# A change to a kernel

A Trainium2 kernel in raw Bass. Each change is traced through the code before it is run; then its result is given, and at the end why.

## The inputs

From the reference program:

~~~python
D_MODEL = 1024
BATCH = 1
SEQ = 512
DEPTH = 1
DEC_BATCH = 8
DEC_SEQ = 1
PAST_LEN = 2048
PAGE_SIZE = 128
NSA_HEADS = 8
NSA_KV_HEADS = 2
NSA_HD = 64
NSA_GROUP = NSA_HEADS // NSA_KV_HEADS
NSA_SCALE = NSA_HD ** -0.5
CMP_BLOCK = 32
CMP_STRIDE = 16
CMP_HID = 128
SEL_BLOCK = 64
SEL_TOP = 16
WINDOW = 512
SEL_Q_BLOCK = 64
WIN_Q_BLOCK = 128
FORCE_SCORE = 1e9
GDN_HEADS = 4
GDN_DK = 128
GDN_DV = 128
CONV_W = 4
GDN_CHUNK = 64
MEM_TOKENS = 256
MEM_HEADS = 4
MEM_HD = 128
MEM_SCALE = MEM_HD ** -0.5
D_FF = 4 * D_MODEL
ROPE_THETA = 10000.0
EPS = 1e-6
Q_NSA = NSA_HEADS * NSA_HD
KV_NSA = NSA_KV_HEADS * NSA_HD
GDN_QK = GDN_HEADS * GDN_DK
GDN_V = GDN_HEADS * GDN_DV
CONV_DIM = 2 * GDN_QK + GDN_V
MEM_Q = MEM_HEADS * MEM_HD
N_BRANCH = 3
IN_SPLITS = (Q_NSA, 6 * KV_NSA, 3 * NSA_HEADS, CONV_DIM, GDN_HEADS, GDN_HEADS, GDN_V, MEM_Q, N_BRANCH * D_MODEL)
IN_DIM = sum(IN_SPLITS)
kernel_name = 'hybrid_nsa_gdn_memory_decoder_step'
~~~

The reference program's inputs, by name, type and shape:

~~~text
x_prompt: float32 [1, 512, 1024]
x_sample: float32 [8, 1, 1024]
cache_cmp_kv: float32 [160, 128, 2, 2, 64]
cache_sel_kv: float32 [160, 128, 2, 2, 64]
cache_win_kv: float32 [8, 512, 2, 2, 64]
state_gdn: float32 [8, 4, 128, 128]
state_gdn_conv: float32 [8, 3, 1536]
cache_mem_kv: float32 [8, 256, 2, 4, 128]
page_table: int32 [8, 16]
mem_prompt: float32 [1, 256, 1024]
g_mix: float32 [1024]
w_in: float32 [1024, 6944]
nsa_q_norm: float32 [64]
nsa_k_norm: float32 [3, 64]
cmp_pe: float32 [2, 32, 64]
cmp_w1: float32 [2, 2048, 128]
cmp_w2: float32 [2, 128, 64]
gdn_conv_w: float32 [4, 1536]
gdn_A_log: float32 [4]
gdn_dt_bias: float32 [4]
gdn_o_norm: float32 [128]
g_mem: float32 [1024]
w_mem_kv: float32 [1024, 1024]
mem_q_norm: float32 [128]
mem_k_norm: float32 [128]
w_br_nsa: float32 [512, 1024]
w_br_gdn: float32 [512, 1024]
w_br_mem: float32 [512, 1024]
w_out: float32 [1024, 1024]
g_ffn: float32 [1024]
w_ff1: float32 [1024, 4096]
w_ff2: float32 [4096, 1024]
~~~

## The kernel

This version passes the check below. Parts that the changes do not touch are left out, as marked.

~~~python
from contextlib import ExitStack
import numpy as np
import concourse.bass as bass
from concourse import mybir
F32 = mybir.dt.float32
I32 = mybir.dt.int32
F32R = mybir.dt.float32r
ALU = mybir.AluOpType
ACT = mybir.ActivationFunctionType
AX = mybir.AxisListType.X
P = 128
DM = 1024
SEQ = 512
NB = 8
NT = SEQ + NB
TT = SEQ // P
HALF = NT // 2
WCOLS = 256
WM = WCOLS // P
# ... lines 20 to 23 left out
NH, NG, HD = 8, 2, 64
HPG = NH // NG
CB, CS = 32, 16
NCMP = PAST // CS - 1
PCMP = SEQ // CS - 1
NSEL = PAST // 64 + 1
WIN = 512
GH, GD = 4, 128
MT, MH, MD = 256, 4, 128
CONV = 3 * GH * GD
CC = CONV // P
DFF = 4 * DM
# ... lines 36 to 38 left out
C_Q, C_KV, C_GN, C_GDN, C_B, C_A, C_Z, C_QM, C_GB, C_END = (
# ... lines 40 to 43 left out
def tok_col(c):
    return c if c < C_GDN else c - (C_B - C_GDN)
def rows(t):
    return P if t < TT else NB
def shape_constants():
# ... lines 49 to 64 left out
    half = HD // 2
# ... lines 66 to 72 left out
    same = (r[:, None] // 32 == r[None, :] // 32) & (h[:, None] // HPG == h[None, :] // HPG) & (h[:, None] < NH) & (h[None, :] < NH)
# ... lines 74 to 80 left out
    return np.concatenate([np.asarray(v, np.float32) for v in parts.values()], 1), at
class Count:
    def __init__(self, sem):
        self.sem, self.n = sem, 0
    def inc(self, ins, k=1):
        ins.then_inc(self.sem, k)
        self.n += k
        return self.n
class Chain(Count):
    def __init__(self, sem, eng):
        super().__init__(sem)
        self.eng = eng
    def step(self, ins):
        self.inc(ins)
        self.eng.wait_ge(self.sem, self.n)
class Steps:
    def __init__(self, sem, names):
        self.sem, self.names, self.n = sem, names, 0
    def done(self, ins, name, t):
        assert self.names[self.n % len(self.names)] == name and self.n // len(self.names) == t, (name, t, self.n)
        ins.then_inc(self.sem, 1)
        self.n += 1
# ... lines 103 to 108 stand in the diff
        self.stack = ExitStack()
        self.const_dram, self.const_at = CONST
    def sb(self, name, shape):
        n, at = -(-int(np.prod(shape[1:])) // 8) * 8, 0
        for a, b in sorted(self.taken.values()):
            if at + n <= a:
                break
            at = max(at, b)
        assert at + n <= self.words and name not in self.taken, (name, at, n, self.taken)
        self.taken[name] = (at, at + n)
        return self.view(name, shape, F32)
    def view(self, name, shape, dtype):
        self.tensors += 1
        t = self.nc.alloc_sbuf_tensor_at(f"{name}_{self.tensors}", shape, dtype, offset=self.base + 4 * self.taken[name][0])
        return t[tuple(slice(0, n) for n in shape)]
    def sbr(self, name, shape):
        if name not in self.taken:
            self.sb(name, shape)
        return self.view(name, shape, F32R)
    def free(self, *names):
        for n in names:
# ... lines 130 to 135 stand in the diff
            if k == name:
                return self.vecs[:, c:c + n]
            c += n
    def C(self, name, a=None, b=None):
        off, n = self.const_at[name]
        a, b = a or 0, n if b is None else b
        return self.consts[:, off + a:off + b]
    def build(self):
        nc = self.nc
        with self.stack:
            self.base = -(-nc.sbuf_base // 32) * 32
# ... lines 147 to 152 stand in the diff
            self.w_loaded = [self.sem(f"w_loaded{i}") for i in range(2)]
            self.w_high, self.w_split = self.sem("w_high"), self.sem("w_split")
            self.x_split = Count(self.sem("x_split"))
            self.issued, self.splits, self.loaded_at = 0, 0, []
            self.acc = self.sem("acc")
            self.units = 0
            self.tile_end = []
            self.tiles = 0
            self.vecs = self.sb("vecs", [P, sum(n for _, n in VECS)])
            self.vecs_loaded = self.sem("vecs_loaded")
# ... lines 163 to 168 stand in the diff
        self.wh = [self.sbr(f"wh{i}", [P, KC, WCOLS]) for i in range(2)]
        self.wl = [self.sbr(f"wl{i}", [P, KC, WCOLS]) for i in range(2)]
    def weight_free(self):
        self.free(*(f"{n}{i}" for n in ("wt", "wh", "wl") for i in range(2)))
    def load_tile(self, sp, srcs, chunks=KC):
# ... lines 174 to 180 left out
        self.loaded_at.append((self.loaded_at[n - 2] if n >= 2 else 0) + 16 * len(srcs))
        self.issued += 1
    def high_low(self, dve, x, high, low, high_sem, high_count):
        dve.tensor_copy(high, x).then_inc(high_sem, 1)
        dve.wait_ge(high_sem, high_count)
        return dve.tensor_tensor(low, x, high.bitcast(F32), ALU.subtract)
# ... lines 187 to 201 left out
        ins = self.high_low(dve, x, high, low, self.x_split.sem, self.x_split.n)
# ... lines 203 to 210 left out
        self.w1 = self.sb("w1", [P, 2, CB // 2, P])
        self.w2 = self.sb("w2", [P, 2, HD])
    def stage_compress(self):
        nc, I, ps = self.nc, self.I, self.ps
        self.hbias = self.sb("hbias", [P, 2])
# ... lines 216 to 218 left out
        self.vc = self.sb("vc", [P, NB, P])
        NCH, J, NP = PAGE // CS, CS // 2, NB * PAGES
# ... lines 221 to 223 left out
        XT = [self.sb(f"XT{i}", [P, 2, J, NG, NP]) for i in range(4)]
        HK = [self.sb(f"HK{i}", [P, NG, NP]) for i in range(2)]
        HV = self.sb("HV", [P, NG, NB, NCH, PAGES])
        S = self.sem
        vec_loaded, const_loaded, w1_loaded, pt_loaded = S("vec_loaded"), S("const_loaded"), S("w1_loaded"), S("pt_loaded")
        chunk_in = [S("chunk_in0"), S("chunk_in1")]
        turned, kept = S("k_turned"), [S("k_kept0"), S("k_kept1")]
        gains_turned, gains, bias_sum, bias = S("gains_turned"), S("gains_kept"), S("bias_sum"), S("bias")
# ... lines 232 to 237 left out
        with nc.Block() as block:
            @block.sync
            def _(sp):
                sp.dma_start(pt[:, :], I["page_table"].rearrange("a (b x) -> (a b) x", x=1)).then_inc(pt_loaded, 16)
                sp.dma_start(self.consts[:, :], self.const_dram).then_inc(const_loaded, 16)
                for n in range(2):
                    self.load_tile(sp, [I["w_mem_kv"][:, WCOLS * n:WCOLS * n + WCOLS]])
            @block.gpsimd
            def _(pool):
                pool.wait_ge(numbered, 1)
                for c in range(NCH):
                    if c >= 2:
                        pool.wait_ge(turned, BANKS * (c - 1))
                    pool.indirect_dma_start(
                        out=raw[c % 2].rearrange("p t v n -> p (t v n)"), out_offset=None, in_=rows_of[:, :],
                        in_offset=bass.IndirectOffsetOnAxis(ap=at8[:, :], axis=0), element_offset=c * CS * 2 * P).then_inc(chunk_in[c % 2], 16)
# ... lines 254 to 329 left out
            def _(act):
# ... lines 331 to 350 left out
                for c in range(NCH):
                    for v in range(2):
# ... lines 353 to 358 left out
                        dst = HV[:, :, :, c, :] if v else HK[c % 2].rearrange("p g (b q) -> p g b q", b=NB)
                        act.activation(dst, ps[:, 4 + v, 0:NG * NP].rearrange("p (g b q) -> p g b q", g=NG, b=NB), ACT.Gelu_apprx_tanh,
                                       bias=self.hbias[:, v:v + 1]).then_inc(gelu, 1)
# ... lines 362 to 384 left out
        nc, I, ps = self.nc, self.I, self.ps
# ... lines 386 to 397 left out
            def _(sp):
                sp.dma_start(x_tok[:, 0:TT, :], I["x_prompt"][0].rearrange("(t p) d -> p t d", p=P)).then_inc(x_loaded[0], 16)
                sp.dma_start(x_tok[0:NB, TT, :], I["x_sample"][:, 0, :]).then_inc(x_loaded[1], 16)
                sp.dma_start(mem_tok[:, :, :], I["mem_prompt"][0].rearrange("(t p) d -> p t d", p=P)).then_inc(x_loaded[2], 16)
            @block.scalar
            def _(act):
                self.norm_act(act, srcs, {0: (x_loaded[0], 16), 4: (x_loaded[1], 16), 5: (x_loaded[2], 16)})
            @block.tensor
            def _(pe):
                self.norm_pe(pe, srcs)
            @block.vector
            def _(dve):
                self.norm_dve(dve, srcs, [[x[:, :, t * P:t * P + rows(t)] for x in (self.uH, self.uL)] for t in range(TT + 1)]
                              + [[x[:, :, t * P:(t + 1) * P] for x in (self.memH, self.memL)] for t in range(2)])
# ... lines 412 to 421 left out
        for i, (src, R, _, _) in enumerate(srcs):
# ... lines 423 to 432 left out
        n, ps = self.n, self.ps
# ... lines 434 to 455 left out
        n, ps = self.n, self.ps
        for i, (_, R, _, _) in enumerate(srcs):
# ... lines 458 to 466 left out
    def dense(self, tag, tiles, units, loads, before=None):
        nc, ps = self.nc, self.ps
        acc, u0, kept = self.acc, self.units, [self.sem(tag + "_kept0"), self.sem(tag + "_kept1")]
# ... lines 470 to 474 left out
            def _(sp):
                for srcs in loads:
                    self.load_tile(sp, srcs)
# ... lines 478 to 490 left out
            def _(act):
                for u, (_, _, _, R, N, dst) in enumerate(units):
                    if u % 2 == 0:
                        act.wait_ge(acc, u0 + u + 1)
                        act.copy(dst, ps[0:R, u % 4, 0:N]).then_inc(kept[0], 1)
# ... lines 496 to 510 left out
        I = self.I
        self.mem_kv = self.sb("mem_kv", [P, 2, 2 * MH * MD])
        self.proj = self.sb("proj", [P, TT + 1, TOKCOLS])
        units = []
# ... lines 515 to 538 left out
        self.dense("proj", tiles, units, tiles[2:])
        self.free("memT", "memH")
        self.weight_free()
    def stage_qk(self):
        nc, I, O, ps, proj = self.nc, self.I, self.O, self.ps, self.proj
        NK = 3 * NG
        self.qT = self.sb("qT", [P, 4, NT])
        self.kT = self.sb("kT", [P, 2 * NG, NT])
        self.qmT = self.sb("qmT", [P, MH, NT])
        self.kmT = self.sb("kmT", [P, MH, MT])
# ... lines 549 to 557 left out
        squared, summed, roots, chain = self.sem("c_squared"), self.sem("c_summed"), self.sem("c_roots"), self.sem("c_chain")
        turned, kept, stored, moved, zeroed = (self.sem("c_" + x) for x in ("turned", "kept", "stored", "moved", "zeroed"))
# ... lines 560 to 567 left out
        with nc.Block() as block:
            @block.gpsimd
            def _(pool):
                pool.memset(self.qblk[:, :, :], 0.0).then_inc(zeroed, 1)
                pool.memset(self.qmpad[:, :, :, :], 0.0).then_inc(zeroed, 1)
                pool.memset(qbd[:, :, :], 0.0).then_inc(zeroed, 1)
                pool.tensor_tensor(self.uT[:, :, :], self.uL.bitcast(F32), self.uH.bitcast(F32), ALU.add).then_inc(joined, 1)
                pool.wait_ge(joined, 1)
            @block.vector
            def _(dve):
                ch = Chain(chain, dve)
                ch.step(dve.memset(ss[:, :, :], 1.0))
                for i in range(TT + 3):
                    dve.wait_ge(squared, 3 * (i + 1) if i <= TT else 3 * (TT + 1) + i - TT)
                    R = rows(i) if i <= TT else P
# ... lines 583 to 603 left out
                for t in range(TT + 1):
                    R, H = rows(t), HD // 2
# ... lines 606 to 632 left out
            ident, banks = self.C("ident"), []
            for t in range(2):
                banks.append(([self.mem_kv[:, t, h * P:(h + 1) * P] for h in range(4)], P, self.kmT[:, :, t * P:(t + 1) * P], ready["mem", t]))
            for t in range(TT + 1):
                R = rows(t)
# ... lines 638 to 658 left out
            def _(act):
                for i in range(TT + 3):
# ... lines 661 to 665 left out
                    if i <= TT:
                        R = rows(i)
# ... lines 668 to 688 left out
                act.wait_ge(kept, NBK)
                act.copy(self.qmpad.rearrange("p b h c -> p b (h c)")[:, :, 0:P:33], self.qmT[:, :, SEQ:NT].rearrange("p h b -> p b h")).then_inc(kept, 1)
            @block.sync
            def _(sp):
                for v in range(2):
                    for h in range(2):
                        sp.dma_start(self.w1[:, v, 8 * h:8 * h + 8, :], I["cmp_w1"].rearrange("v (m p) f -> v p m f", p=P)[v, :, 8 * h:8 * h + 8]).then_inc(w_loaded, 16)
                sp.dma_start(self.w2[:, :, :], I["cmp_w2"].rearrange("v f d -> f v d")).then_inc(w_loaded, 16)
                for i in range(2):
                    sp.dma_start(self.vnew[:, i], proj[0:NB, TT, C_KV + 256 * (i + 1) + P:C_KV + 256 * (i + 2)]).then_inc(moved, 16)
                sp.dma_start(O["s_win"][:, 0:WIN - 1], I["cache_win_kv"][:, 1:WIN]).then_inc(stored, 16)
                sp.wait_ge(chain, ready["mem", 1])
                sp.dma_start(O["p_mem"][0].rearrange("(t p) v h d -> p t (v h d)", p=P), self.mem_kv[:, :, :]).then_inc(stored, 16)
                sp.wait_ge(chain, ready[TT])
                for i, name in enumerate(("cmp", "sel", "win")):
                    c = C_KV + 256 * i
                    sp.dma_start(O["p_" + name][0].rearrange("(t p) v g d -> p t (v g d)", p=P), proj[:, 0:TT, c:c + 256]).then_inc(stored, 16)
                    sp.dma_start(O["s_" + name][:, WIN - 1 if name == "win" else 0].rearrange("b v g d -> b (v g d)"), proj[0:NB, TT, c:c + 256]).then_inc(stored, 16)
                sp.wait_ge(stored, 16 * 8)
                sp.wait_ge(moved, 32)
        self.free("sq", "ropetmp", "qbd", "ssq", "uH")
    def stage_prompt_attention(self):
        assert SEQ // 64 <= 16 and SEQ <= WIN
        nc, I, ps, proj = self.nc, self.I, self.ps, self.proj
        self.pt = self.sb("pt", [1, NB * PAGES]).bitcast(I32)
        self.slots = {j: self.sb(f"slot{j}", [P, PAGES * 256]) for j in (0, 2)}
        self.pt_loaded, self.filled = self.sem("e_pt"), [self.sem(f"e_slot{j}") for j in range(4)]
        XT, HT = self.sb("XT", [P, 4, SEQ // 2]), self.sb("HT", [P, 2, 2, PCMP])
        kc = self.sb("kcp", [P, NG, 32])
        vc = self.sb("vcp", [32, P])
# ... lines 719 to 752 stand in the diff
                sp.dma_start(self.pt[:, :], I["page_table"].rearrange("(a b) p -> a (b p)", a=1)).then_inc(self.pt_loaded, 16)
                sp.wait_ge(self.pt_loaded, 16)
                for j in (0, 2):
                    self.load_pages(sp, j, j)
            @block.gpsimd
# ... lines 758 to 829 stand in the diff
                        scores(u + 1)
                    if u < NU:
# ... lines 832 to 876 stand in the diff
                        bank = ps[g * HD:(g + 1) * HD, q, :].rearrange("p (c v t e) -> p c v t e", c=2, v=2, e=2)
                        for e in range(2):
# ... lines 879 to 933 stand in the diff
        with eng.Fori(0, PAGES) as p:
            page = eng.value_load(self.pt[0:1, bass.ds(p + b * PAGES, 1)], min_val=0, max_val=pool_kv.shape[0] - 1)
            eng.dma_start(dst[:, bass.ds(p, 1)], pool_kv[bass.ds(page, 1)].rearrange("a r c -> r a c")).then_inc(self.filled[j], 16)
    def stage_sample_attention(self):
        nc, I, O, ps, proj = self.nc, self.I, self.O, self.ps, self.proj
        ident = self.C("ident")
# ... lines 940 to 942 left out
        KT = [self.sb(f"KT{i}", [P, PAST]) for i in range(2)]
# ... lines 944 to 946 left out
        pc, PTc = self.sb("pc", [P, NCMP]), self.sb("PTc", [P, P])
        imp = self.sb("imp", [P, 4, NSEL])
        bias = self.sb("bias", [P, R4, NSEL])
# ... lines 950 to 956 left out
        NTL = {"sel": PAGES, "win": WIN // P, "mem": MT // P}
# ... lines 958 to 960 left out
        for br, _ in jobs:
            base.append(base[-1] + 4 * KU[br] + PU[br])
        loads = []
        at = [0] * 4
        for br, _ in jobs:
            at = [a + 16 * (PAGES if br == "sel" else 1) for a in at]
            loads.append(list(at))
        S = self.sem
        filled, slot_free = self.filled, S("e_slot_free")
        e_s, e_max, e_exp, e_pt, e_ptk, e_imp, e_o, chain = (S("e1_" + x) for x in ("s", "max", "exp", "pt", "ptk", "imp", "o", "chain"))
        turned, kept, s_done, s_read, nmax, p_ready, o_ready, o_read = (S("e_turned"), [S("e_kept0"), S("e_kept1")], S("e_scores"), S("e_sread"),
# ... lines 972 to 987 left out
        with nc.Block() as block:
# ... lines 989 to 1004 left out
            def _(pool):
                for n in range(len(jobs)):
                    for j in (1, 3):
                        load(pool, n, j)
            @block.tensor
            def _(pe):
# ... lines 1011 to 1030 left out
                for n, (br, r) in enumerate(jobs):
                    T = NTL[br]
# ... lines 1033 to 1079 left out
            def keep_keys(eng, copy, k, n):
                br, r = jobs[n]
                u = base[n]
                for j in range(4):
                    for i in range(KU[br]):
                        if u % 2 == k:
# ... lines 1086 to 1089 left out
                            if br == "mem":
                                dst = KT[j % 2][:, 0:MH * MT].rearrange("p (h t) -> p h t", h=MH)[:, :, i * P:(i + 1) * P]
                                src = src.rearrange("p (h t) -> p h t", h=MH)
                            else:
                                dst = KT[j % 2][:, i * 512:(i + 1) * 512]
# ... lines 1095 to 1194 left out
        I = self.I
# ... lines 1196 to 1199 left out
        tiles, units = [], []
# ... lines 1201 to 1208 left out
        nc, I, O, ps, proj, graw = self.nc, self.I, self.O, self.ps, self.proj, self.graw
        ident = self.C("ident")
# ... lines 1211 to 1216 left out
        S = self.sem
        buf_in, turned, kept, convd, silu, gates, gact, stored, zeroed = (S("f_" + x) for x in ("buf", "turned", "kept", "conv", "silu", "g", "gact", "stored", "zero"))
        chain = S("f_chain")
# ... lines 1220 to 1223 left out
            def _(sp):
                sp.dma_start(buf[:, :], I["state_gdn_conv"].rearrange("b j c -> (b j) c")).then_inc(buf_in, 16)
                sp.dma_start(O["s_conv"][:, 0:2], I["state_gdn_conv"][:, 1:3]).then_inc(stored, 16)
                sp.wait_ge(kept, 6)
                sp.dma_start(O["p_conv"][0], newc[0:3, :]).then_inc(stored, 16)
                sp.dma_start(O["s_conv"][:, 2], newc[3:3 + NB, :]).then_inc(stored, 16)
                sp.wait_ge(stored, 48)
# ... lines 1231 to 1311 left out
        nc, I, O, ps, proj = self.nc, self.I, self.O, self.ps, self.proj
        ident, cT = self.C("ident"), self.cT
# ... lines 1314 to 1317 left out
        X, XT = [B["X0"], B["X1"]], [B["XT0"], B["XT1"]]
        sc = self.sb("g_sc", [P, 12, GH])
        DEC, DL, LAST, ED, EDL, EL, RQ, RK, RQE, RKB, RKBE, RKD = range(12)
        so = self.sb("g_so", [P, GH])
        S = self.sem
        L = 7
# ... lines 1324 to 1329 left out
        bank = lambda b: ps[:, b, :].rearrange("p (h d) -> p h d", h=GH)
# ... lines 1331 to 1334 left out
            def _(sp):
                v.wait(sp, "state", TT - 1)
                sp.dma_start(O["p_state"][0].rearrange("h k v -> k h v"), B["state"][:, :, :]).then_inc(stored, 16)
                sp.wait_ge(stored, 16)
# ... lines 1339 to 1436 left out
                    v.done(dve.tensor_tensor(sc[:, DL, :], sc[:, LAST, :], sc[:, DEC, :], ALU.subtract), "sc", t)
# ... lines 1438 to 1501 left out
        nc, I, O, ps, proj = self.nc, self.I, self.O, self.ps, self.proj
        ident, cT = self.C("ident"), self.cT
# ... lines 1504 to 1508 left out
        pairs = self.sb("s_pairs", [P, HB, 2])
# ... lines 1510 to 1518 left out
        S = self.sem
# ... lines 1520 to 1526 left out
            def _(sp):
                for h in range(GH):
                    sp.dma_start(S0[:, h], I["state_gdn"][:, h].rearrange("b k v -> k b v")).then_inc(s_in, 16)
                for srcs, chunks in self.merge_tiles()[0:2]:
                    self.load_tile(sp, srcs, chunks)
                for h in range(GH):
                    v.wait(sp, f"add{2 * h + 1}", 0)
                    sp.dma_start(O["s_state"][:, h].rearrange("b k v -> k b v"), S0[:, h]).then_inc(stored, 16)
                sp.wait_ge(stored, 64)
# ... lines 1536 to 1590 left out
                v.done(dve.tensor_copy(pairs[:, :, 1], qkn[:, 0:HB]), "pairs", 0)
# ... lines 1592 to 1625 left out
        I, tiles = self.I, []
        for br, w in enumerate((I["w_br_nsa"], I["w_br_gdn"], I["w_br_mem"])):
# ... lines 1628 to 1636 left out
        nc, ps, proj = self.nc, self.ps, self.proj
        ident = self.C("ident")
        self.oH, self.oL = oH, oL = self.sbr("oH", [P, 3, 4, NT]), self.sbr("oL", [P, 3, 4, NT])
        turned, oH_kept, oL_kept = (self.sem("t_" + x) for x in ("turned", "oH_kept", "oL_kept"))
# ... lines 1641 to 1644 left out
            def _(pe):
                for i in range(NO):
                    br, t = i // (TT + 1), i % (TT + 1)
                    if i >= 8:
                        pe.wait_ge(oL_kept, i - 7)
                    for c in range(4):
                        ins = pe.transpose(ps[:, i % 8, c * P:c * P + rows(t)], proj[0:rows(t), t, cols[br] + c * P:cols[br] + (c + 1) * P],
                                           ident[0:rows(t), 0:rows(t)])
                    ins.then_inc(turned, 1)
            @block.vector
            def _(dve):
                for i in range(NO):
                    br, t = i // (TT + 1), i % (TT + 1)
                    dve.wait_ge(turned, i + 1)
                    cut = lambda x: x[:, br, :, t * P:t * P + rows(t)]
                    src = ps[:, i % 8, :].rearrange("p (c t) -> p c t", c=4)[:, :, 0:rows(t)]
                    self.high_low(dve, src, cut(oH), cut(oL), oH_kept, i + 1).then_inc(oL_kept, 1)
                dve.wait_ge(oL_kept, NO)
        self.free("proj")
    def stage_merge(self):
        nc, ps, oH, oL = self.nc, self.ps, self.oH, self.oL
# ... lines 1666 to 1670 left out
        S = self.sem
# ... lines 1672 to 1674 left out
        NU, PAIRS = len(U), len(tiles) // 2
# ... lines 1676 to 1682 left out
            def _(sp):
                for srcs, chunks in tiles[2:]:
                    self.load_tile(sp, srcs, chunks)
                for srcs in self.out_tiles()[0:2]:
                    self.load_tile(sp, srcs)
# ... lines 1688 to 1704 left out
            def _(act):
                for q in range(PAIRS):
                    for i, (m, tok) in enumerate(U):
                        u = q * NU + i
                        act.wait_ge(acc, u0 + 2 * q * NU + i + 1)
                        if q:
                            act.wait_ge(taken, u - NU + 1)
                        act.activation(sig[:, m, tok], ps[:, u % 4, 0:HALF], ACT.Sigmoid).then_inc(gated, 1)
# ... lines 1713 to 1741 left out
        nc, I, ps = self.nc, self.I, self.ps
# ... lines 1743 to 1756 left out
            def _(sp):
                sp.dma_start(h[:, 0:TT, :], I["x_prompt"][0].rearrange("(t p) d -> p t d", p=P)).then_inc(x_in, 16)
                sp.dma_start(h[0:NB, TT, :], I["x_sample"][:, 0, :]).then_inc(x_in_sample, 16)
                for srcs in tiles[2:]:
                    self.load_tile(sp, srcs)
                for n in range(2):
                    self.load_tile(sp, [I["w_ff1"][:, WCOLS * n:WCOLS * (n + 1)]])
# ... lines 1764 to 1775 left out
            def _(act):
                self.norm_act(act, srcs, {t: (h_ready, UN * (len(tiles) - 1) + t + 1) for t in range(UN)})
# ... lines 1778 to 1794 left out
        nc, I, O, ps, h = self.nc, self.I, self.O, self.ps, self.h
# ... lines 1796 to 1798 left out
        relu, squared, high, low, summed, copied, turned, added, stored, zeroed = (
            self.sem("ff_" + x) for x in ("relu", "squared", "high", "low", "summed", "copied", "turned", "added", "stored", "zeroed"))
        acc, u0, first = self.acc, self.units, self.tiles
        U, QUARTERS, HT = self.tile_units(), DFF // DM, DM // WCOLS
        NU, QT = len(U), 2 * HT
# ... lines 1804 to 1861 left out
            def _(act):
                with act.Fori(0, QUARTERS) as q:
                    for k in range(QU):
                        act.wait_ge(acc, q * (2 * QU) + (u0 + k + 1))
                        act.activation(positive[:, k % 4, :], ps[:, k % 4, 0:HALF], ACT.Relu).then_inc(relu, 1)
# ... lines 1867 to 1919 left out
    arrays, ins = {}, {}
# ... lines 1921 to 1924 left out
        ins[name] = nc.dram_tensor("in_" + name, a.shape, mybir.dt.from_np(a.dtype), kind="ExternalInput").ap()
# ... lines 1926 to 1931 left out
~~~

## The check

Each version is built for the chip and then run in the instruction-level simulator with its race detector on. The run must end, and the outputs must be finite and agree with the reference within bounds. A version can fail by a data race, a semaphore race, a deadlock, NaN or inf, wrong values, a read of memory that it has not written, or a refusal by the build. The simulator fills memory that was never written with NaN and refuses most reads of bytes that still belong to an earlier tile.

## Change 1, to the kernel above

~~~diff
--- before.py
+++ after.py
@@ -103,6 +103,14 @@
     def wait(self, eng, name, t):
         if t >= 0:
             eng.wait_ge(self.sem, t * len(self.names) + self.names.index(name) + 1)
+def by_key(*programs):
+    live = [[next(x), n, x] for n, x in enumerate(programs)]
+    while live:
+        low = min(live, key=lambda x: x[:2])
+        try:
+            low[0] = next(low[2])
+        except StopIteration:
+            live.remove(low)
 class Kernel:
     def __init__(self, nc, I, O, CONST):
         self.nc, self.I, self.O = nc, I, O
@@ -130,6 +138,15 @@
             del self.taken[n]
     def sem(self, name):
         return self.stack.enter_context(self.nc.semaphore(name))
+    def retire(self):
+        if self.local:
+            self.nc.clear_and_free_semaphores(self.local)
+            self.nc.all_engine_barrier()
+            self.local = []
+    def local_sem(self, name):
+        s = self.nc.alloc_semaphore(name=name)
+        self.local.append(s)
+        return s
     def V(self, name):
         c = 0
         for k, n in VECS:
@@ -147,6 +164,7 @@
             self.words = (nc.sbuf_usable_end - self.base) // 4
             self.tensors = 0
             self.taken = {}
+            self.local = []
             self.ps = self.stack.enter_context(nc.psum_tensor("ps", [P, 8, 512], F32))
             self.consts = self.sb("consts", [P, sum(n for _, n in self.const_at.values())])
             self.gcol = self.sb("gcol", [P, 104])
@@ -163,6 +181,7 @@
             stages = self.stages()
             for s in stages:
                 s()
+                self.retire()
     def weight_setup(self):
         if "wt0" not in self.taken:
             self.wt = [self.sb(f"wt{i}", [P, KC, WCOLS]) for i in range(2)]
@@ -719,34 +738,28 @@
         self.gate = self.sb("gate", [P, TT + 1, 3 * NH])
         sc, cs = self.sb("sc", [P, NH, 32]), self.sb("cs", [P, 2, NH])
         PTc = self.sb("PTc", [32, NH, P])
-        Pb, PTb = [self.sb(f"Pb{i}", [P, SEQ]) for i in range(2)], [self.sb(f"PTb{i}", [P, SEQ]) for i in range(2)]
-        nm, rs, rg = self.sb("nm", [P, 2]), self.sb("rs", [P, 4]), self.sb("rg", [P, 2])
-        S = self.sem
+        Pm, PTm = self.sb("Pm", [P, 2, MT]), self.sb("PTm", [P, 2, MT])
+        mm, ms, mr = self.sb("mm", [P, 2]), self.sb("ms", [P, 4]), self.sb("mr", [P, 2])
+        Pb = [self.sb(f"Pb{i}", [P, 2, SEQ]) for i in range(2)]
+        PTb = self.view("w1", [P, 2, 2, SEQ], F32)
+        PTb = [PTb[:, i] for i in range(2)]
+        nm, rs, rg = self.sb("nm", [P, 2, 2]), self.sb("rs", [P, 4, 2]), self.sb("rg", [P, 2, 2])
+        S = self.local_sem
         w_loaded = self.w1_loaded
         turned, kept, gelu, small_ready, small_kept = (S("d_" + x) for x in ("turned", "kept", "gelu", "small", "smallkept"))
         gates, zeroed = S("d_gates"), S("d_zeroed")
-        c_s, c_max, c_exp, c_p, c_t, c_tk, c_o, c_chain = (S("dc_" + x) for x in ("s", "max", "exp", "p", "t", "tk", "o", "chain"))
+        c_s, c_max, c_exp, c_p, c_t, c_tk, c_o, c_done, c_chain = (S("dc_" + x) for x in ("s", "max", "exp", "p", "t", "tk", "o", "done", "chain"))
+        m_s, m_max, m_p, m_t, m_tk, m_o, m_done, m_chain = (S("dm_" + x) for x in ("s", "max", "exp", "turned", "kept", "out", "done", "chain"))
         s_ready, nmax, p_ready, pt_ready, pt_kept, o_ready, o_done, v_chain = (S("u_" + x) for x in (
             "scores", "max", "exp", "turned", "kept", "out", "done", "chain"))
         hid0 = 2 * NB
         ident = self.C("ident")
-        units = []
-        for qt in range(TT):
-            q = slice(qt * P, (qt + 1) * P)
-            for h in range(NH):
-                g, lo = h // HPG, h % 2 * HD
-                for br in range(2):
-                    vcol = C_KV + 256 * (br + 1) + P + g * HD
-                    units.append(dict(
-                        q=self.qT[lo:lo + HD, h // 2, q], k=self.kT[lo:lo + HD, br * NG + g, 0:(qt + 1) * P], n=qt + 1, causal=True,
-                        v=[proj[:, t, vcol:vcol + HD] for t in range(qt + 1)], N=HD, gate=self.gate[:, qt, 3 * h + 1 + br:3 * h + 2 + br],
-                        dst=proj[:, qt, h * HD:(h + 1) * HD]))
-            for h in range(MH):
-                c = tok_col(C_QM) + h * MD
-                units.append(dict(q=self.qmT[:, h, q], k=self.kmT[:, h, :], n=MT // P, causal=False,
-                                  v=[self.mem_kv[:, t, MH * MD + h * MD:MH * MD + (h + 1) * MD] for t in range(MT // P)], N=MD, gate=None,
-                                  dst=proj[:, qt, c:c + MD]))
-        NU = len(units)
+        query = lambda qt: slice(qt * P, (qt + 1) * P)
+        pairs = [(qt, h) for qt in range(TT) for h in range(NH)]
+        mems = [(qt, h) for qt in range(TT) for h in range(MH)]
+        NU, NM, MB = len(pairs), len(mems), MT // P
+        cmp_key = lambda qt, k: 6 + 2 * qt + k / 4
+        mem_key = lambda u: u + 0.1
         with nc.Block() as block:
             @block.sync
             def _(sp):
@@ -758,72 +771,116 @@
             def _(pool):
                 pool.memset(kc[:, :, :], 0.0).then_inc(zeroed, 1)
                 pool.memset(vc[:, :], 0.0).then_inc(zeroed, 1)
-            @block.tensor
-            def _(pe):
+            def cmp_pe(pe):
+                yield 0
                 for q in range(2):
                     for c in range(4):
                         a = C_KV + c % 2 * P
                         ins = pe.transpose(ps[:, q, c * P:(c + 1) * P], proj[:, 2 * q + c // 2, a:a + P], ident)
                     ins.then_inc(turned, 1)
+                yield 2
                 pe.wait_ge(w_loaded, 80)
                 pe.wait_ge(kept, 4)
                 for v in range(2):
                     for m in range(CB // 2):
-                        ins = pe.matmul(ps[:, 4 + v, 0:2 * PCMP], self.w1[:, v, m, :], XT[:, 2 * v:2 * v + 2, m:m + 8 * (PCMP - 1) + 1:8],
+                        ins = pe.matmul(ps[:, 5 + v, 0:2 * PCMP], self.w1[:, v, m, :], XT[:, 2 * v:2 * v + 2, m:m + 8 * (PCMP - 1) + 1:8],
                                         start=(m == 0), stop=(m == CB // 2 - 1))
                     ins.then_inc(self.hid_ready, 1)
+                yield 4
                 pe.wait_ge(gelu, 2)
                 for g in range(NG):
                     for half in range(2):
-                        pe.matmul(ps[half * HD:half * HD + HD, 3, g * 32:g * 32 + PCMP], self.w2[:, 0, :], HT[:, 0, g, :], start=True, stop=True)
+                        pe.matmul(ps[half * HD:half * HD + HD, 7, g * 32:g * 32 + PCMP], self.w2[:, 0, :], HT[:, 0, g, :], start=True, stop=True)
                 for g in range(NG):
-                    ins = pe.matmul(ps[0:PCMP, 2, g * HD:(g + 1) * HD], HT[:, 1, g, :], self.w2[:, 1, :], start=True, stop=True)
+                    ins = pe.matmul(ps[0:PCMP, 1, g * HD:(g + 1) * HD], HT[:, 1, g, :], self.w2[:, 1, :], start=True, stop=True)
                 ins.then_inc(small_ready, 1)
-                pe.wait_ge(small_kept, 2)
                 for qt in range(TT):
-                    if qt:
+                    yield cmp_key(qt, 0)
+                    if qt == 0:
+                        pe.wait_ge(small_kept, 2)
+                    else:
                         pe.wait_ge(c_p, qt)
                     for h in range(NH):
                         lo = h % 2 * HD
-                        ins = pe.matmul(ps[:, 5 + h % 2, h // 2 * 32:(h // 2 + 1) * 32], self.qT[lo:lo + HD, h // 2, qt * P:(qt + 1) * P],
+                        ins = pe.matmul(ps[:, 5 + h % 2, h // 2 * 32:(h // 2 + 1) * 32], self.qT[lo:lo + HD, h // 2, query(qt)],
                                         kc[lo:lo + HD, h // HPG, :], start=True, stop=True)
                     ins.then_inc(c_s, 1)
+                    yield cmp_key(qt, 4)
                     pe.wait_ge(c_p, qt + 1)
+                    if qt:
+                        pe.wait_ge(c_tk, 2 * qt)
                     for h in range(NH):
-                        if h == 0 and qt:
-                            pe.wait_ge(c_tk, 2 * qt)
                         ins = pe.transpose(ps[0:32, h // HPG, h % HPG * P:(h % HPG + 1) * P], sc[:, h % 2 * HPG + h // 2, :], ident)
                         if h % HPG == HPG - 1:
                             ins.then_inc(c_t, 1)
+                    yield cmp_key(qt, 7)
                     pe.wait_ge(c_tk, 2 * qt + 2)
                     if qt:
-                        pe.wait_ge(o_done, qt)
+                        pe.wait_ge(c_done, qt)
                     for h in range(NH):
                         g = h // HPG
                         ins = pe.matmul(ps[:, 7, h * HD:(h + 1) * HD], PTc[:, h, :], vc[:, g * HD:(g + 1) * HD], start=True, stop=True)
                     ins.then_inc(c_o, 1)
-                pe.wait_ge(o_done, TT)
+            def mem_pe(pe):
+                for u in range(NM + 2):
+                    yield mem_key(u)
+                    if u < NM:
+                        qt, h = mems[u]
+                        if u >= 2:
+                            pe.wait_ge(m_p, u - 1)
+                        pe.matmul(ps[:, 2 + u % 2, 0:MT], self.qmT[:, h, query(qt)], self.kmT[:, h, :], start=True, stop=True).then_inc(m_s, 1)
+                    if 1 <= u <= NM:
+                        w = u - 1
+                        pe.wait_ge(m_p, w + 1)
+                        if w >= 2:
+                            pe.wait_ge(m_tk, w - 1)
+                        for c in range(MB):
+                            ins = pe.transpose(ps[:, 2 + w % 2, MT + c * P:MT + (c + 1) * P], Pm[:, w % 2, c * P:(c + 1) * P], ident)
+                        ins.then_inc(m_t, 1)
+                    if u >= 2:
+                        w = u - 2
+                        h = mems[w][1]
+                        pe.wait_ge(m_tk, w + 1)
+                        if w >= 4:
+                            pe.wait_ge(m_done, w - 3)
+                        for c in range(MB):
+                            ins = pe.matmul(ps[:, 4, w % 4 * P:(w % 4 + 1) * P], PTm[:, w % 2, c * P:(c + 1) * P],
+                                            self.mem_kv[:, c, MH * MD + h * MD:MH * MD + (h + 1) * MD], start=(c == 0), stop=(c == MB - 1))
+                        ins.then_inc(m_o, 1)
+            @block.tensor
+            def _(pe):
+                by_key(cmp_pe(pe), mem_pe(pe))
                 def scores(u):
-                    x = units[u]
+                    qt, h = pairs[u]
+                    g, lo, L = h // HPG, h % 2 * HD, (qt + 1) * P
                     if u >= 2:
-                        pe.wait_ge(p_ready, u - 1)
-                    pe.matmul(ps[:, u % 2, 0:x["n"] * P], x["q"], x["k"], start=True, stop=True).then_inc(s_ready, 1)
+                        pe.wait_ge(p_ready, 2 * (u - 1))
+                    for br in range(2):
+                        ins = pe.matmul(ps[:, 2 * (u % 2) + br, 0:L], self.qT[lo:lo + HD, h // 2, query(qt)], self.kT[lo:lo + HD, br * NG + g, 0:L],
+                                        start=True, stop=True)
+                    ins.then_inc(s_ready, 1)
                 def turn(u):
-                    x = units[u]
-                    pe.wait_ge(p_ready, u + 1)
-                    if u >= 2:
-                        pe.wait_ge(pt_kept, u - 1)
-                    for c in range(x["n"]):
-                        ins = pe.transpose(ps[:, 2 + u % 2, c * P:(c + 1) * P], Pb[u % 2][:, c * P:(c + 1) * P], ident)
-                    ins.then_inc(pt_ready, 1)
+                    for br in range(2):
+                        pe.wait_ge(p_ready, 2 * u + br + 1)
+                        if u:
+                            pe.wait_ge(pt_kept, 2 * (u - 1) + br + 1)
+                        for c in range(pairs[u][0] + 1):
+                            ins = pe.transpose(ps[:, 4 + br, c * P:(c + 1) * P], Pb[u % 2][:, br, c * P:(c + 1) * P], ident)
+                        ins.then_inc(pt_ready, 1)
                 def values(u):
-                    x = units[u]
-                    pe.wait_ge(pt_kept, u + 1)
-                    if u >= 2:
-                        pe.wait_ge(o_done, TT + u - 1)
-                    for c in range(x["n"]):
-                        ins = pe.matmul(ps[:, 4 + u % 2, 0:x["N"]], PTb[u % 2][:, c * P:(c + 1) * P], x["v"][c], start=(c == 0), stop=(c == x["n"] - 1))
+                    qt, h = pairs[u]
+                    g = h // HPG
+                    if u >= 4:
+                        pe.wait_ge(o_done, 2 * (u - 3))
+                    for br in range(2):
+                        pe.wait_ge(pt_kept, 2 * u + br + 1)
+                        vcol = C_KV + 256 * (br + 1) + P + g * HD
+                        for c in range(qt + 1):
+                            ins = pe.matmul(ps[:, 6, u % 4 * P + br * HD:u % 4 * P + (br + 1) * HD], PTb[u % 2][:, br, c * P:(c + 1) * P],
+                                            proj[:, c, vcol:vcol + HD], start=(c == 0), stop=(c == qt))
                     ins.then_inc(o_ready, 1)
+                pe.wait_ge(c_done, TT)
+                pe.wait_ge(m_done, NM)
                 scores(0)
                 for u in range(NU + 1):
                     if u + 1 < NU:
@@ -832,45 +889,69 @@
                         turn(u)
                     if u:
                         values(u - 1)
-            @block.scalar
-            def _(act):
+            def cmp_act(act):
+                yield 0
                 for t in range(TT + 1):
                     act.activation(self.gate[0:rows(t), t, :], proj[0:rows(t), t, C_GN:C_GN + 24], ACT.Sigmoid).then_inc(gates, 1)
+                yield 2
                 for v in range(2):
                     act.wait_ge(self.hid_ready, hid0 + v + 1)
-                    act.activation(HT[:, v, :, :], ps[:, 4 + v, 0:2 * PCMP].rearrange("p (g n) -> p g n", g=2),
+                    act.activation(HT[:, v, :, :], ps[:, 5 + v, 0:2 * PCMP].rearrange("p (g n) -> p g n", g=2),
                                    ACT.Gelu_apprx_tanh, bias=self.hbias[:, v:v + 1]).then_inc(gelu, 1)
                 for qt in range(TT):
+                    yield cmp_key(qt, 0)
                     act.wait_ge(c_max, qt + 1)
                     act.activation(sc[:, :, :], sc[:, :, :], ACT.Exp).then_inc(c_exp, 1)
+                    yield cmp_key(qt, 4)
                     for i in range(2):
                         act.wait_ge(c_t, 2 * qt + i + 1)
                         if qt:
                             act.wait_ge(c_o, qt)
                         act.copy(PTc[:, HPG * i:HPG * i + HPG, :], ps[0:32, i, :].rearrange("p (h t) -> p h t", h=HPG)).then_inc(c_tk, 1)
+            def mem_act(act):
+                for u in range(NM + 1):
+                    yield mem_key(u)
+                    if u < NM:
+                        act.wait_ge(m_max, u + 1)
+                        if u >= 2:
+                            act.wait_ge(m_t, u - 1)
+                        if u >= 4:
+                            act.wait_ge(m_done, u - 3)
+                        act.activation(Pm[:, u % 2, :], ps[:, 2 + u % 2, 0:MT], ACT.Exp, bias=mm[:, u % 2:u % 2 + 1],
+                                       accum_out=ms[:, u % 4:u % 4 + 1]).then_inc(m_p, 1)
+                    if u:
+                        w = u - 1
+                        act.wait_ge(m_t, w + 1)
+                        if w >= 2:
+                            act.wait_ge(m_o, w - 1)
+                        act.copy(PTm[:, w % 2, :], ps[:, 2 + w % 2, MT:2 * MT]).then_inc(m_tk, 1)
+            @block.scalar
+            def _(act):
+                by_key(cmp_act(act), mem_act(act))
                 def exp(u):
-                    x = units[u]
-                    L = x["n"] * P
+                    L = (pairs[u][0] + 1) * P
                     act.wait_ge(nmax, u + 1)
-                    if u >= 2:
-                        act.wait_ge(pt_ready, u - 1)
                     if u >= 4:
-                        act.wait_ge(o_done, TT + u - 3)
-                    act.activation(Pb[u % 2][:, 0:L], ps[:, u % 2, 0:L], ACT.Exp, bias=nm[:, u % 2:u % 2 + 1],
-                                   accum_out=rs[:, u % 4:u % 4 + 1]).then_inc(p_ready, 1)
+                        act.wait_ge(o_done, 2 * (u - 3))
+                    for br in range(2):
+                        if u >= 2:
+                            act.wait_ge(pt_ready, 2 * (u - 2) + br + 1)
+                        act.activation(Pb[u % 2][:, br, 0:L], ps[:, 2 * (u % 2) + br, 0:L], ACT.Exp, bias=nm[:, u % 2, br:br + 1],
+                                       accum_out=rs[:, u % 4, br:br + 1]).then_inc(p_ready, 1)
                 def keep(u):
-                    L = units[u]["n"] * P
-                    act.wait_ge(pt_ready, u + 1)
+                    L = (pairs[u][0] + 1) * P
                     if u >= 2:
                         act.wait_ge(o_ready, u - 1)
-                    act.copy(PTb[u % 2][:, 0:L], ps[:, 2 + u % 2, 0:L]).then_inc(pt_kept, 1)
+                    for br in range(2):
+                        act.wait_ge(pt_ready, 2 * u + br + 1)
+                        act.copy(PTb[u % 2][:, br, 0:L], ps[:, 4 + br, 0:L]).then_inc(pt_kept, 1)
                 for u in range(NU + 1):
                     if u < NU:
                         exp(u)
                     if u:
                         keep(u - 1)
-            @block.vector
-            def _(dve):
+            def cmp_dve(dve):
+                yield 0
                 for q in range(2):
                     dve.wait_ge(turned, q + 1)
                     for g in range(NG):
@@ -879,55 +960,74 @@
                             dst = XT.rearrange("p (v g) t -> p v g t", v=2)[e * HD:(e + 1) * HD, :, g, q * P:(q + 1) * P]
                             ins = dve.tensor_copy(dst.rearrange("p v (c t) -> p c v t", c=2), bank[:, :, :, :, e])
                         ins.then_inc(kept, 1)
+                yield 4
                 dve.wait_ge(small_ready, 1)
                 dve.wait_ge(zeroed, 2)
-                dve.tensor_copy(kc[:, :, 0:PCMP], ps[:, 3, 0:64].rearrange("p (g n) -> p g n", g=2)[:, :, 0:PCMP]).then_inc(small_kept, 1)
-                dve.tensor_copy(vc[0:PCMP, :], ps[0:PCMP, 2, 0:P]).then_inc(small_kept, 1)
+                dve.tensor_copy(kc[:, :, 0:PCMP], ps[:, 7, 0:64].rearrange("p (g n) -> p g n", g=2)[:, :, 0:PCMP]).then_inc(small_kept, 1)
+                dve.tensor_copy(vc[0:PCMP, :], ps[0:PCMP, 1, 0:P]).then_inc(small_kept, 1)
                 dve.wait_ge(gates, TT + 1)
                 ch = Chain(c_chain, dve)
                 over = lambda a: a.unsqueeze(1).broadcast_to([P, NH, 32])
                 each = lambda a: a.unsqueeze(2).broadcast_to([P, NH, 32])
                 for qt in range(TT):
+                    yield cmp_key(qt, 0)
                     dve.wait_ge(c_s, qt + 1)
                     ch.step(dve.tensor_tensor(sc.rearrange("p (e h) n -> p e h n", e=2), ps[:, 5:7, 0:HPG * 32].rearrange("p e (h n) -> p e h n", h=HPG),
                                               self.C("cmpbias", 32 * qt, 32 * qt + 32).unsqueeze(1).unsqueeze(1).broadcast_to([P, 2, HPG, 32]), ALU.add))
                     ch.step(dve.tensor_reduce(cs[:, 0, :], sc[:, :, :], AX, ALU.max))
                     dve.tensor_tensor(sc[:, :, :], sc[:, :, :], each(cs[:, 0, :]), ALU.subtract).then_inc(c_max, 1)
+                    yield cmp_key(qt, 2)
                     dve.wait_ge(c_exp, qt + 1)
                     ch.step(dve.tensor_reduce(cs[:, 1, :], sc[:, :, :], AX, ALU.add))
                     ch.step(dve.reciprocal(cs[:, 1, :], cs[:, 1, :]))
                     ch.step(dve.tensor_tensor(sc[:, :, :], sc[:, :, :], each(cs[:, 1, :]), ALU.mult))
                     dve.tensor_tensor(sc[:, :, :], sc[:, :, :], over(self.C("cmpok", 32 * qt, 32 * qt + 32)), ALU.mult).then_inc(c_p, 1)
+                    yield cmp_key(qt, 7)
                     dve.wait_ge(c_o, qt + 1)
                     g0 = self.gate[:, qt, 0:3 * NH:3].unsqueeze(2).broadcast_to([P, NH, HD])
-                    dve.tensor_tensor(proj[:, qt, 0:NH * HD].rearrange("p (h d) -> p h d", d=HD), ps[:, 7, :].rearrange("p (h d) -> p h d", d=HD), g0, ALU.mult).then_inc(o_done, 1)
-                dve.wait_ge(o_done, TT)
+                    dve.tensor_tensor(proj[:, qt, 0:NH * HD].rearrange("p (h d) -> p h d", d=HD), ps[:, 7, :].rearrange("p (h d) -> p h d", d=HD), g0, ALU.mult).then_inc(c_done, 1)
+            def mem_dve(dve):
+                ch = Chain(m_chain, dve)
+                for u in range(NM + 2):
+                    yield mem_key(u)
+                    if u < NM:
+                        dve.wait_ge(m_s, u + 1)
+                        dve.tensor_reduce(mm[:, u % 2:u % 2 + 1], ps[:, 2 + u % 2, 0:MT], AX, ALU.max, negate=True).then_inc(m_max, 1)
+                    if u >= 2:
+                        w = u - 2
+                        qt, h = mems[w]
+                        c = tok_col(C_QM) + h * MD
+                        dve.wait_ge(m_o, w + 1)
+                        ch.step(dve.reciprocal(mr[:, w % 2:w % 2 + 1], ms[:, w % 4:w % 4 + 1]))
+                        dve.tensor_scalar(proj[:, qt, c:c + MD], ps[:, 4, w % 4 * P:(w % 4 + 1) * P], mr[:, w % 2:w % 2 + 1], None, ALU.mult).then_inc(m_done, 1)
+            @block.vector
+            def _(dve):
+                by_key(cmp_dve(dve), mem_dve(dve))
+                dve.wait_ge(c_done, TT)
                 vch = Chain(v_chain, dve)
                 def biggest(u):
-                    x = units[u]
-                    L = x["n"] * P
+                    L = (pairs[u][0] + 1) * P
                     dve.wait_ge(s_ready, u + 1)
-                    if x["causal"]:
-                        vch.step(dve.tensor_tensor(ps[:, u % 2, L - P:L], ps[:, u % 2, L - P:L], self.C("causal"), ALU.add))
-                    dve.tensor_reduce(nm[:, u % 2:u % 2 + 1], ps[:, u % 2, 0:L], AX, ALU.max, negate=True).then_inc(nmax, 1)
+                    s = ps[:, 2 * (u % 2):2 * (u % 2) + 2, :]
+                    vch.step(dve.tensor_tensor(s[:, :, L - P:L], s[:, :, L - P:L], self.C("causal").unsqueeze(1).broadcast_to([P, 2, P]), ALU.add))
+                    dve.tensor_reduce(nm[:, u % 2, :], s[:, :, 0:L], AX, ALU.max, negate=True).then_inc(nmax, 1)
                 def finish(u):
-                    x = units[u]
-                    out, r = ps[:, 4 + u % 2, 0:x["N"]], rg[:, u % 2:u % 2 + 1]
+                    qt, h = pairs[u]
+                    dst, r = proj[:, qt, h * HD:(h + 1) * HD], rg[:, u % 2, :]
                     dve.wait_ge(o_ready, u + 1)
-                    vch.step(dve.reciprocal(r, rs[:, u % 4:u % 4 + 1]))
-                    if x["gate"] is None:
-                        dve.tensor_scalar(x["dst"], out, r, None, ALU.mult).then_inc(o_done, 1)
-                    else:
-                        vch.step(dve.tensor_tensor(r, r, x["gate"], ALU.mult))
-                        dve.wait_ge(o_done, TT + u)
-                        dve.scalar_tensor_tensor(x["dst"], out, r, x["dst"], ALU.mult, ALU.add).then_inc(o_done, 1)
+                    vch.step(dve.reciprocal(r, rs[:, u % 4, :]))
+                    vch.step(dve.tensor_tensor(r, r, self.gate[:, qt, 3 * h + 1:3 * h + 3], ALU.mult))
+                    for br in range(2):
+                        if br:
+                            dve.wait_ge(o_done, 2 * u + 1)
+                        dve.scalar_tensor_tensor(dst, ps[:, 6, u % 4 * P + br * HD:u % 4 * P + (br + 1) * HD], r[:, br:br + 1], dst, ALU.mult, ALU.add).then_inc(o_done, 1)
                 for u in range(NU + 2):
                     if u < NU:
                         biggest(u)
                     if u >= 2:
                         finish(u - 2)
-        self.free("w1", "w2", "hbias", "XT", "HT", "kcp", "vcp", "sc", "cs", "PTc", "Pb0", "Pb1", "PTb0", "PTb1", "nm", "rs", "rg",
-                  "qT", "kT", "qmT", "kmT", "mem_kv")
+        self.free("w1", "w2", "hbias", "XT", "HT", "kcp", "vcp", "sc", "cs", "PTc", "Pm", "PTm", "mm", "ms", "mr", "Pb0", "Pb1",
+                  "nm", "rs", "rg", "qT", "kT", "qmT", "kmT", "mem_kv")
     def load_pages(self, eng, b, j):
         pool_kv = self.I["cache_sel_kv"].rearrange("n r v g d -> n r (v g d)")
         dst = self.slots[j].rearrange("p (t c) -> p t c", t=PAGES)
~~~

### Trace

1. Hunks in order.
 - `by_key` merges generators by ascending key.
 - `retire` and `local_sem` add semaphores that are cleared and freed after each stage. `self.local = []` is set in `build`, and `self.retire()` follows each `s()`.
 - Buffers: `Pm`, `PTm`, `mm`, `ms`, `mr` are new. `Pb` becomes [P,2,512] twice, `PTb` becomes a view of `w1`, and `nm`, `rs`, `rg` gain a branch column. The `d_`, `dc_`, `dm_` and `u_` semaphores are local.
 - PE: compressed work uses banks 0, 1, 5, 6, 7. Memory attention uses banks 2, 3, 4. The pair loop uses banks 0-3 for scores, 4-5 for transposes and 6 for outputs.
 - ACT and DVE get matching generators, and the free list changes.

2. Is the merged order free of deadlock? Compressed keys are 0, 2, 4, then 6+2qt+k/4. Memory keys are u+0.1. Every engine follows the same ascending order, so each wait must look to an earlier key, or to the same key without a cycle.
 - Key 2: PE waits `kept` 4 (DVE key 0), and ACT waits `hid_ready` (PE key 2).
 - Key 4: PE waits `gelu` 2 (ACT key 2), and DVE waits `small_ready` (PE key 4).
 - qt=0: PE 6 waits `small_kept` (DVE 4). DVE 6 waits `c_s`, ACT 6 waits `c_max`, DVE 6.5 waits `c_exp`. PE 7 waits `c_p` 1, ACT 7 waits `c_t`, PE 7.75 waits `c_tk` 2, DVE 7.75 waits `c_o`.
 - qt=3: PE 12 waits `c_p` 3, set at DVE 10.5. PE 13.75 waits `c_done` 3, set at DVE 11.75.
 No compressed wait points to a later key.

3. Memory units. At PE u=2, scores(2) waits `m_p` 1, turn(1) waits `m_p` 2 (ACT 1.1), and values(0) waits `m_tk` 1 (ACT 1.1). ACT 2 waits `m_max` 3 and `m_t` 1, then copy(1) waits `m_t` 2 (PE 2). DVE 2 waits `m_s` 3, then `m_o` 1 (PE 2).
 At u=8, PE waits `m_p` 7, `m_p` 8, `m_tk` 6, `m_tk` 7 and `m_done` 3. ACT waits `m_done` 5, which is finish(4) at DVE 6.
 At u=17 only values(15) and finish(15) remain, and they need `m_tk` 16 and `m_o` 16. The generators end without leaving a wait short.

4. Reuse of memory buffers. `Pm[u%2]` waits `m_t` u-1, so the transpose of u-2 has read it. `PTm[w%2]` waits `m_o` w-1. `ms[u%4]` waits `m_done` u-3. `mm[u%2]` is rewritten only after `m_s` u+1, and that PE step had waited for exp(u-2). Bank 4 slot w%4 waits `m_done` w-3. Each byte range has its reader finished before the next writer.

5. Do compressed bank moves collide in bytes? Hidden sums are in banks 5 and 6, and `gelu` 2 is waited before scores reuse them. `vc` sits in bank 1, which the initial transposes used until `kept` 4. `kc` is in bank 7. `pe.wait_ge(small_kept, 2)` at qt=0 precedes the bank 1 transposes and bank 7 values.

6. Accumulation groups. The Trainium skill on PSUM says `first_mm` clears the bits of a whole bank over the written quadrants, so two open groups that both use `first_mm` in one bank and quadrant would break. The `m` loops of 16, the two-chunk memory loop and the `qt+1` value loop each run with no yield inside, and the next group begins after the previous has stopped. Completed data keep their bytes. No partial sum is lost.

7. Pair loop counts. `p_ready`, `pt_kept`, `pt_ready` and `o_done` rise by 2 per unit; `s_ready`, `nmax` and `o_ready` by 1.
 - u=0: `p_ready` 1 and 2 are met by exp(0), which needs `nmax` 1.
 - u=1: turn(1) waits `p_ready` 3, `pt_kept` 1, then 4 and 2. keep(0) needs only `pt_ready` 1 and 2.
 - u=5: scores(5) waits `p_ready` 8, so exp(3) is complete. values(5) and exp(5) wait `o_done` 4, so finish(1) is complete and both slot 1 and `rs[1]` are free. keep(5) waits `o_ready` 4.
 - u=31: finish waits `o_ready` 32, then `o_done` 63 between branches.
 PE at iteration u waits for exp(u), keep(u-1) and finish(u-5), and none of those needs a later PE step.

8. Entry to the pair loop: banks 2-4 are freed by `m_done` NM (16) and `m_tk` 16, bank 5 by `c_p` 4, and bank 6 the same. DVE waits `c_done` TT before `finish` reads `dst`, so the compressed result is there for both additions.

9. Does `PTb` overwrite live weights? `w1` holds 2·16·128 = 4096 words and the view covers 2048. ACT waited for `hid_ready` before `gelu`, so the last read of `w1` is over; keep(0) comes later on that queue. All columns 0:L are written before `values` reads them.

10. Operand legality. `s[:, :, L-P:L]` is one PSUM input plus an SBUF constant; the reduce of [P,2,L] gives [P,2]. The gate slice `3 * h + 1:3 * h + 3` matches the old `3*h+1+br`. `scalar_tensor_tensor` reads PSUM, SBUF and a [P,1] scalar. DVE read-after-write pairs go through `vch.step`, or through the `o_done` wait for `dst`.

11. Space: `Pb` now costs what `Pb` and `PTb` cost before, and `Pm` with `PTm` adds 1024 words plus small ones. The total cannot be formed from the printed lines.

12. Semaphore clear: no DMA increments a local semaphore; `pt_loaded` and `filled` stay persistent. `retire` runs after the Block closes and is followed by `all_engine_barrier`. What the Block's own exit orders is not printed, so nothing is built on it.

13. Shared banks. copy(0) on ACT reads bank 2 columns 256:512 while scores(2) may write columns 0:256, held only by `m_p` 1. In the pair loop values(u) may write bank 6 while finish(u-1) reads another slot. The Trainium skill on PSUM says two engines in one bank and quadrant collide on the chip even at disjoint columns. Nothing in the code orders these two. The bytes are disjoint, so no value is overwritten; whether the simulator reports the bank itself is not shown.

14. Weighing: values, counts and byte-level order all close. The one open item is step 13, unordered by bank but ordered by byte. The riskiest new access is the four-slot bank 6, whose byte reuse is closed by `pe.wait_ge(o_done, 2 * (u - 3))`. The forecast is a pass, with a reported bank conflict as the main alternative.

Verdict before the run: it passes the check (chance of passing: 58 in 100).

### Result

The version failed with a data race.

~~~text
PsumBankConflict: PSUM bank conflict (core 0): PE WRITE(ps) and the earlier Activation READ(ps) both use PSUM bank 2, partitions 0-31, and nothing orders them: the earlier instruction is Activation instruction #259 and engine PE is only synchronized with Activation instructions through #257.
Prior Instruction I-4775 : ACT TensorCopy wait:S[dm_turned]>=1 out=[dt.float32@PTm_73_3729_set:[[512, 128], [1, 256]]] in=[dt.float32@ps_set+1280:[[4096, 128], [1, 256]]]  update:S[dm_kept]++1
Current Instruction I-3862 :  PE Matmult wait:S[dm_exp]>=1 out=[dt.float32@ps_set+1024:[[4096, 128], [1, 256]]] in=[dt.float32@kmT_50_3334_set+512:[[1024, 128], [1, 256]], dt.float32@qmT_49_3333_set+1040:[[2080, 128], [1, 128]]] start_tensor_calc=True stop_tensor_calc=True tile_size=(128, 128) tile_position=(0, 0)  update:S[dm_s]++1
~~~

## Trying a fix

Step 13 found it: #259, the Activation copy(0), reads bank 2 columns 256:512, while PE scores(2), held by `m_p` 1 (#257), writes columns 0:256. Scores need `m_tk`. Banks 4 and 6 share the slip: bank 4 needs the preceding `m_done`; outputs can alternate banks 6 and 7.

~~~diff
--- before.py
+++ after.py
@@ -829,4 +829,5 @@
                         if u >= 2:
                             pe.wait_ge(m_p, u - 1)
+                            pe.wait_ge(m_tk, u - 1)
                         pe.matmul(ps[:, 2 + u % 2, 0:MT], self.qmT[:, h, query(qt)], self.kmT[:, h, :], start=True, stop=True).then_inc(m_s, 1)
                     if 1 <= u <= NM:
@@ -842,6 +843,6 @@
                         h = mems[w][1]
                         pe.wait_ge(m_tk, w + 1)
-                        if w >= 4:
-                            pe.wait_ge(m_done, w - 3)
+                        if w:
+                            pe.wait_ge(m_done, w)
                         for c in range(MB):
                             ins = pe.matmul(ps[:, 4, w % 4 * P:(w % 4 + 1) * P], PTm[:, w % 2, c * P:(c + 1) * P],
@@ -871,11 +872,11 @@
                     qt, h = pairs[u]
                     g = h // HPG
-                    if u >= 4:
-                        pe.wait_ge(o_done, 2 * (u - 3))
+                    if u >= 2:
+                        pe.wait_ge(o_done, 2 * (u - 1))
                     for br in range(2):
                         pe.wait_ge(pt_kept, 2 * u + br + 1)
                         vcol = C_KV + 256 * (br + 1) + P + g * HD
                         for c in range(qt + 1):
-                            ins = pe.matmul(ps[:, 6, u % 4 * P + br * HD:u % 4 * P + (br + 1) * HD], PTb[u % 2][:, br, c * P:(c + 1) * P],
+                            ins = pe.matmul(ps[:, 6 + u % 2, u % 4 * P + br * HD:u % 4 * P + (br + 1) * HD], PTb[u % 2][:, br, c * P:(c + 1) * P],
                                             proj[:, c, vcol:vcol + HD], start=(c == 0), stop=(c == qt))
                     ins.then_inc(o_ready, 1)
@@ -1021,5 +1022,5 @@
                         if br:
                             dve.wait_ge(o_done, 2 * u + 1)
-                        dve.scalar_tensor_tensor(dst, ps[:, 6, u % 4 * P + br * HD:u % 4 * P + (br + 1) * HD], r[:, br:br + 1], dst, ALU.mult, ALU.add).then_inc(o_done, 1)
+                        dve.scalar_tensor_tensor(dst, ps[:, 6 + u % 2, u % 4 * P + br * HD:u % 4 * P + (br + 1) * HD], r[:, br:br + 1], dst, ALU.mult, ALU.add).then_inc(o_done, 1)
                 for u in range(NU + 2):
                     if u < NU:
~~~

Scores(u) now follows copy(u-2) at ACT step u-1, and values(w) follows finish(w-1) at DVE step w+1, before PE step w+2. Pair values(u) follows finish(u-2) in its bank; `c_done` TT frees bank 7. All new waits look backwards, so no deadlock is expected, and no space is added. The remaining risk is a hidden fault in the `w1` view or in clearing semaphores. A pass is likely. Chance of passing: 85 in 100.

The patched version passed the check.

The pass confirms that the three bank guards together satisfy the check; no run tested one alone, and the patched version was not run on a chip. The patch cures the fault with real order. It gives up scores(u) beside copy(u-2) and values(w) beside finish(w-1) in bank 4. The `m_p` u-1 wait before scores(u) was redundant even before the patch: turn(u-2), one PE step earlier, waits for the same count. The printed lines show no other place to mend.

## Why change 1 failed

The deciding rule, stated by the message and by the Trainium skill on PSUM, is that engines must be ordered per bank and quadrant; disjoint columns do not help. Before the change `u % 2`, `2 + u % 2` and `4 + u % 2` gave scores, transposes and outputs separate banks, each with a wait reaching the reader two units back.

A chip would be exposed too: that page measured overlapping TensorE writes and ScalarE reads at disjoint columns raising `PSUM_COLLISION`, mostly with wrong data read. Whether these two overlap in time on a chip was not run.

The trace in hindsight. Step 13 named the exact pair and cited the rule, then set it aside because "whether the simulator reports the bank itself is not shown". The check lists data races, and the result counts a PSUM bank conflict as one, so an unordered pair in one bank decided the case. Step 14 therefore weighed it wrongly.

Steps 4 and 5 asked only about bytes; step 4's "Each byte range has its reader finished" is true but insufficient for PSUM. By the same count bank 4 was open: values(w) waited `m_done` w-3, so finish(w-1) might still read another slot. The patched version waits `m_done` w.

The bank 6 exposure in step 13 is real by the code, though no message reported it: the wait for `2 * (u - 3)` left finish(u-1) unordered. In the patched version `6 + u % 2` puts finish(u-1) in the other bank, and `2 * (u - 1)` completes finish(u-2) first.

To carry over. When a change packs scores, transposes or output slots of several units into one PSUM bank, check every pair of engines by bank and quadrant, and require a wait covering the other engine's last access even when the columns are disjoint.
